# Causal mask for the second request's decay matrices: ScalarE seeds the PSUM banks and the segment matmul accumulates onto them

A Trainium2 kernel in raw Bass, reviewed for correctness before it was run.

## The reference

~~~python
import math
import jax, jax.numpy as jnp
from jax import lax
import numpy as np
D_MODEL = 1024
BATCH = 1
SEQ = 256
DEPTH = 2
DEC_BATCH = 1
DEC_SEQ = 256
PAST_LEN = 128
D_FF = 2816
CONF_WIDTH = D_MODEL
CONF_KERNEL = 31
SSD_EXPAND = 2
SSD_INNER = SSD_EXPAND * D_MODEL
SSD_HEAD_DIM = 64
SSD_HEADS = SSD_INNER // SSD_HEAD_DIM
SSD_GROUPS = 8
SSD_STATE = 128
SSD_CONV = 5
SSD_CHUNK = 128
SSD_CONV_DIM = SSD_INNER + 2 * SSD_GROUPS * SSD_STATE
N_IN = 2 * CONF_WIDTH + SSD_INNER + SSD_CONV_DIM + 2 * SSD_HEADS + 2 * D_MODEL
EPS = 1e-6
kernel_name = "hybrid_conformer_ssd_gated_encoder"
def _rms_norm(x, g):
    xf = x.astype(jnp.float32)
    y = xf * lax.rsqrt(jnp.mean(xf * xf, axis=-1, keepdims=True) + EPS)
    return (y * g.astype(jnp.float32)).astype(x.dtype)
def _layer_norm(x, g, b):
    xf = x.astype(jnp.float32)
    mu = jnp.mean(xf, axis=-1, keepdims=True)
    var = jnp.mean(jnp.square(xf - mu), axis=-1, keepdims=True)
    y = (xf - mu) * lax.rsqrt(var + EPS)
    return (y * g.astype(jnp.float32) + b.astype(jnp.float32)).astype(x.dtype)
def _gated_group_rms_norm(y, z, g):
    bsz, l, d = y.shape
    v = (y * jax.nn.silu(z)).astype(jnp.float32).reshape(bsz, l, SSD_GROUPS, d // SSD_GROUPS)
    v = v * lax.rsqrt(jnp.mean(v * v, axis=-1, keepdims=True) + EPS)
    return (v.reshape(bsz, l, d) * g.astype(jnp.float32)).astype(y.dtype)
def _swiglu(x, w_up, w_down):
    a, b = jnp.split(x @ w_up, 2, axis=-1)
    return (jax.nn.silu(a) * b) @ w_down
def _dwconv_centred(x, w, b):
    k = w.shape[0]
    y = lax.conv_general_dilated(
        x, w.astype(x.dtype)[:, None, :], window_strides=(1,),
        padding=[(k // 2, k // 2)], dimension_numbers=("NWC", "WIO", "NWC"),
        feature_group_count=x.shape[-1])
    return y + b.astype(x.dtype)
def _ssd_scan(x, dt, A, B, C):
    bsz, l, h, p = x.shape
    g, n = B.shape[-2:]
    r = h // g
    q = SSD_CHUNK
    c = l // q
    xc = x.reshape(bsz, c, q, g, r, p)
    dtc = dt.reshape(bsz, c, q, g, r)
    Bc = B.reshape(bsz, c, q, g, n)
    Cc = C.reshape(bsz, c, q, g, n)
    a = dtc * A.astype(jnp.float32).reshape(g, r)
    a_cum = jnp.cumsum(a, axis=2)
    xdt = xc.astype(jnp.float32) * dtc[..., None]
    seg = a_cum[:, :, :, None] - a_cum[:, :, None, :]
    tril = jnp.tril(jnp.ones((q, q), dtype=bool))[:, :, None, None]
    decay = jnp.exp(jnp.where(tril, seg, -jnp.inf))
    scores = jnp.einsum("bcign,bcjgn->bcijg", Cc, Bc).astype(jnp.float32)
    y_diag = jnp.einsum("bcijgr,bcjgrp->bcigrp", scores[..., None] * decay, xdt)
    decay_to_end = jnp.exp(a_cum[:, :, -1:] - a_cum)
    states = jnp.einsum("bcjgn,bcjgrp->bcgrpn", Bc.astype(jnp.float32),
                        xdt * decay_to_end[..., None])
    chunk_decay = jnp.exp(a_cum[:, :, -1])
    def step(s, inp):
        st, dec = inp
        return s * dec[..., None, None] + st, s
    s0 = jnp.zeros((bsz, g, r, p, n), jnp.float32)
    _, prev = lax.scan(step, s0, (jnp.moveaxis(states, 1, 0), jnp.moveaxis(chunk_decay, 1, 0)))
    prev = jnp.moveaxis(prev, 0, 1)
    y_off = jnp.einsum("bcign,bcgrpn->bcigrp", Cc.astype(jnp.float32), prev) * jnp.exp(a_cum)[..., None]
    return (y_diag + y_off).reshape(bsz, l, h, p).astype(x.dtype)
def _conformer_branch(p_glu, dw_w, dw_b, ln_g, ln_b, w_out):
    a, gate = jnp.split(p_glu, 2, axis=-1)
    v = a * jax.nn.sigmoid(gate)
    v = _dwconv_centred(v, dw_w, dw_b)
    v = jax.nn.silu(_layer_norm(v, ln_g, ln_b))
    return v @ w_out
def _ssd_branch(p_z, p_xbc, p_dt, conv_w, conv_b, dt_bias, A_log, D_skip, norm_g, w_out):
    bsz, l, _ = p_z.shape
    xbc = jax.nn.silu(_dwconv_centred(p_xbc, conv_w, conv_b))
    xs, Bm, Cm = jnp.split(xbc, [SSD_INNER, SSD_INNER + SSD_GROUPS * SSD_STATE], axis=-1)
    xs = xs.reshape(bsz, l, SSD_HEADS, SSD_HEAD_DIM)
    Bm = Bm.reshape(bsz, l, SSD_GROUPS, SSD_STATE)
    Cm = Cm.reshape(bsz, l, SSD_GROUPS, SSD_STATE)
    dt_raw = p_dt.astype(jnp.float32).reshape(bsz, l, 2, SSD_HEADS)
    dt = jax.nn.softplus(dt_raw + dt_bias.astype(jnp.float32))
    A = -jnp.exp(A_log.astype(jnp.float32))
    y_fwd = _ssd_scan(xs, dt[:, :, 0], A[0], Bm, Cm)
    flip = lambda t: jnp.flip(t, axis=1)
    y_bwd = flip(_ssd_scan(flip(xs), flip(dt[:, :, 1]), A[1], flip(Bm), flip(Cm)))
    y = y_fwd + y_bwd + xs * D_skip.astype(xs.dtype)[:, None]
    y = _gated_group_rms_norm(y.reshape(bsz, l, SSD_INNER), p_z, norm_g)
    return y @ w_out
def _trunk(x, ffn1_norm, ffn1_w_up, ffn1_w_down, mix_norm, w_in, gate_bias,
           conf_dw_w, conf_dw_b, conf_ln_g, conf_ln_b, conf_w_out,
           ssd_conv_w, ssd_conv_b, ssd_dt_bias, ssd_A_log, ssd_D, ssd_norm, ssd_w_out,
           w_o, ffn2_norm, ffn2_w_up, ffn2_w_down, final_norm):
    splits = [2 * CONF_WIDTH,
              2 * CONF_WIDTH + SSD_INNER,
              2 * CONF_WIDTH + SSD_INNER + SSD_CONV_DIM,
              2 * CONF_WIDTH + SSD_INNER + SSD_CONV_DIM + 2 * SSD_HEADS]
    for i in range(DEPTH):
        x = x + 0.5 * _swiglu(_rms_norm(x, ffn1_norm[i]), ffn1_w_up[i], ffn1_w_down[i])
        u = _rms_norm(x, mix_norm[i])
        proj = u @ w_in[i]
        p_glu, p_z, p_xbc, p_dt, p_gate = jnp.split(proj, splits, axis=-1)
        y_a = _conformer_branch(p_glu, conf_dw_w[i], conf_dw_b[i], conf_ln_g[i], conf_ln_b[i], conf_w_out[i])
        y_b = _ssd_branch(p_z, p_xbc, p_dt, ssd_conv_w[i], ssd_conv_b[i], ssd_dt_bias[i],
                          ssd_A_log[i], ssd_D[i], ssd_norm[i], ssd_w_out[i])
        g_a, g_b = jnp.split(jax.nn.sigmoid(p_gate + gate_bias[i]), 2, axis=-1)
        x = x + (g_a * y_a + g_b * y_b) @ w_o[i]
        x = x + 0.5 * _swiglu(_rms_norm(x, ffn2_norm[i]), ffn2_w_up[i], ffn2_w_down[i])
    return _rms_norm(x, final_norm)
def setup_inputs(seed: int = 0) -> dict:
    key = jax.random.key(seed)
    ks = jax.random.split(key, 32)
    f32 = jnp.float32
    nrm = lambda k, shape, s: jax.random.normal(k, shape, f32) * s
    gain = lambda k, shape: 1.0 + 0.02 * jax.random.normal(k, shape, f32)
    u_dt = jax.random.uniform(ks[20], (DEPTH, 2, SSD_HEADS), f32)
    dt0 = jnp.exp(u_dt * (math.log(0.1) - math.log(0.001)) + math.log(0.001))
    dt_bias = dt0 + jnp.log(-jnp.expm1(-dt0))
    A_log = jnp.log(jax.random.uniform(ks[21], (DEPTH, 2, SSD_HEADS), f32, minval=1.0, maxval=16.0))
    return {
        "x_prompt": jax.random.normal(ks[0], (BATCH, SEQ, D_MODEL), f32),
        "x_sample": jax.random.normal(ks[1], (DEC_BATCH, DEC_SEQ, D_MODEL), f32),
        "ffn1_norm": gain(ks[2], (DEPTH, D_MODEL)),
        "ffn1_w_up": nrm(ks[3], (DEPTH, D_MODEL, 2 * D_FF), D_MODEL ** -0.5),
        "ffn1_w_down": nrm(ks[4], (DEPTH, D_FF, D_MODEL), D_FF ** -0.5),
        "mix_norm": gain(ks[5], (DEPTH, D_MODEL)),
        "w_in": nrm(ks[6], (DEPTH, D_MODEL, N_IN), D_MODEL ** -0.5),
        "gate_bias": nrm(ks[7], (DEPTH, 2 * D_MODEL), 0.02),
        "conf_dw_w": nrm(ks[8], (DEPTH, CONF_KERNEL, CONF_WIDTH), CONF_KERNEL ** -0.5),
        "conf_dw_b": nrm(ks[9], (DEPTH, CONF_WIDTH), 0.02),
        "conf_ln_g": gain(ks[10], (DEPTH, CONF_WIDTH)),
        "conf_ln_b": nrm(ks[11], (DEPTH, CONF_WIDTH), 0.02),
        "conf_w_out": nrm(ks[12], (DEPTH, CONF_WIDTH, D_MODEL), CONF_WIDTH ** -0.5),
        "ssd_conv_w": nrm(ks[13], (DEPTH, SSD_CONV, SSD_CONV_DIM), SSD_CONV ** -0.5),
        "ssd_conv_b": nrm(ks[14], (DEPTH, SSD_CONV_DIM), 0.02),
        "ssd_dt_bias": dt_bias,
        "ssd_A_log": A_log,
        "ssd_D": 1.0 + 0.1 * jax.random.normal(ks[15], (DEPTH, SSD_HEADS), f32),
        "ssd_norm": gain(ks[16], (DEPTH, SSD_INNER)),
        "ssd_w_out": nrm(ks[17], (DEPTH, SSD_INNER, D_MODEL), SSD_INNER ** -0.5),
        "w_o": nrm(ks[18], (DEPTH, D_MODEL, D_MODEL), D_MODEL ** -0.5),
        "ffn2_norm": gain(ks[19], (DEPTH, D_MODEL)),
        "ffn2_w_up": nrm(ks[22], (DEPTH, D_MODEL, 2 * D_FF), D_MODEL ** -0.5),
        "ffn2_w_down": nrm(ks[23], (DEPTH, D_FF, D_MODEL), D_FF ** -0.5),
        "final_norm": gain(ks[24], (D_MODEL,)),
    }
def reference(x_prompt, x_sample, ffn1_norm, ffn1_w_up, ffn1_w_down, mix_norm, w_in, gate_bias,
              conf_dw_w, conf_dw_b, conf_ln_g, conf_ln_b, conf_w_out,
              ssd_conv_w, ssd_conv_b, ssd_dt_bias, ssd_A_log, ssd_D, ssd_norm, ssd_w_out,
              w_o, ffn2_norm, ffn2_w_up, ffn2_w_down, final_norm):
    params = (ffn1_norm, ffn1_w_up, ffn1_w_down, mix_norm, w_in, gate_bias,
              conf_dw_w, conf_dw_b, conf_ln_g, conf_ln_b, conf_w_out,
              ssd_conv_w, ssd_conv_b, ssd_dt_bias, ssd_A_log, ssd_D, ssd_norm, ssd_w_out,
              w_o, ffn2_norm, ffn2_w_up, ffn2_w_down, final_norm)
    y_prompt = _trunk(x_prompt, *params)
    y_sample = _trunk(x_sample, *params)
    return (y_prompt, y_sample)
_drawn_inputs = setup_inputs
def setup_inputs(seed=0):
    import zlib
    import numpy as np
    out = dict(_drawn_inputs(seed))
    spreads = {}
    factors = {'ffn1_norm': 4.079,
     'gate_bias': 8.0,
     'conf_dw_b': 3.501,
     'conf_ln_g': 27.127,
     'conf_ln_b': 28.727,
     'ssd_conv_b': 2.752,
     'ssd_norm': 19.461,
     'ffn2_norm': 5.839,
     'final_norm': 8.164}
    for name, (base, spread) in spreads.items():
        noise = np.random.default_rng([zlib.crc32(name.encode()), seed]).standard_normal(out[name].shape)
        drawn = base * np.exp(spread * noise) if base else spread * noise
        out[name] = __import__('jax').numpy.asarray(drawn.astype(out[name].dtype))
    for name, factor in factors.items():
        out[name] = (out[name] * factor).astype(out[name].dtype)
    return out
~~~

## The kernel before

This version passed the check below.

Parts that the change does not touch are left out, as marked.

~~~python
from contextlib import ExitStack
import concourse.bass as bass
from concourse import mybir
F32 = mybir.dt.float32
F32R = mybir.dt.float32r
ALU = mybir.AluOpType
ACT = mybir.ActivationFunctionType
P = 128
RING = 4
AHEAD = 3
EPS = 1e-6
BIG = 1e9
HEAD = 64
HPG = 4
TAPS = 5
def trunk(nc, io):
    x_prompt, x_sample = io["x_prompt"], io["x_sample"]
    SEQ, DM = x_prompt.shape[1:]
    DEPTH = io["w_in"].shape[0]
    FF = io["ffn1_w_down"].shape[1]
    DWK = io["conf_dw_w"].shape[1]
    HALO = DWK // 2
    T = 2 * SEQ
    KD = DM // P
    FT = FF // P
    NG = KD
    XT_ = 2 * KD
    NH = NG * HPG
    GF = HPG * HEAD
    NC = T // P
    CPR = SEQ // P
    assert T == 512 and CPR == 2 and DM == 1024 and DWK == 31
    C_A, C_GATE, C_Z = 0, DM, 2 * DM
    C_X = C_Z + 2 * DM
    C_B = C_X + 2 * DM
    C_C = C_B + DM
    C_DT = C_C + DM
    C_GA = C_DT + 2 * NH
    C_GB = C_GA + DM
    PARTS = [(0, 8), (8, 8), (16, FT - 16)]
    FFN_SLABS = 2 * FT + KD * len(PARTS)
    S_GROUP = FFN_SLABS
    S_GB = S_GROUP + 8 * NG
    S_GA = S_GB + KD
    S_SSDO = S_GA + KD
    S_CONF = S_SSDO + 2 * KD
    S_WO = S_CONF + KD
    S_FFN2 = S_WO + KD
    NSLAB = S_FFN2 + FFN_SLABS
    assert all(s % RING == 0 for s in (S_GROUP, S_SSDO, S_GB, S_GA, S_CONF, S_WO, S_FFN2, NSLAB))
    P_FFN1, P_MIX, P_FFN2, P_FIN = 0, KD, 2 * KD, 3 * KD
    P_LNG, P_LNB, P_DWB, P_SN = 4 * KD, 5 * KD, 6 * KD, 7 * KD
    P_CB = P_SN + XT_
    P_GBIAS = P_CB + 4 * KD
    P_DW = P_GBIAS + 2 * KD
    P_CW = P_DW + DWK * KD
    NPRM = P_CW + TAPS * 4 * KD
    BROWS = [P_DW, P, DWK * KD - P, P, TAPS * 4 * KD - P]
    PB = sum(BROWS[:-1])
    NCONST = 11 + 3 * DEPTH
    ND, NA = 19, 4
    NB = NC // 2
    EPR, EPG = 6, 12
    c_dram = nc.dram_tensor("conv_spill", [2, KD, P, SEQ], F32, kind="Internal").ap()
    y_dram = nc.dram_tensor("y_spill", [XT_, P, T], F32, kind="Internal").ap()
    kview = lambda w: w.rearrange("l (k p) f -> p (l k) f", p=P)
    W_UP = [kview(io["ffn1_w_up"]), kview(io["ffn2_w_up"])]
    W_DOWN = [kview(io["ffn1_w_down"]), kview(io["ffn2_w_down"])]
    W_IN, W_CONF, W_SSD, W_O = (kview(io[n]) for n in ("w_in", "conf_w_out", "ssd_w_out", "w_o"))
    with ExitStack() as ctx:
        def sb(name, shape, dt=F32, at=ctx):
            return at.enter_context(nc.sbuf_tensor(name, shape, dt))
        def sem(name):
            return ctx.enter_context(nc.semaphore(name))
# ... lines 75 to 120 left out
        with ExitStack() as s3:
            M = sb("M", [P, 2, 2, HPG, 2, P], at=s3)
        ga = sb("ga", [P, KD, T])
        with ExitStack() as s3:
# ... lines 125 to 128 left out
            R = sb("R", [P, 2, 2, HPG, P], F32R, at=s3)
            SC = sb("SC", [P, NC, SEQ], at=s3)
            LX = sb("LX", [P, NC, P], F32R, at=s3)
# ... lines 132 to 136 left out
        with ExitStack() as s3:
# ... lines 138 to 140 left out
            Q = sb("Q", [P, 2, NC, P], F32R, at=s3)
            Lr = sb("Lr", [P, 2, NC, P], F32R, at=s3)
            cacc = sb("cacc", [P, 2, T], at=s3)
            vp = sb("vp", [P, 2, 2, SEQ + 2 * HALO], at=s3)
            cwg = sb("cwg", [P, DWK], at=s3)
        mtmp = sb("mtmp", [P, 2, T])
        mu = sb("mu", [P, T])
        with ExitStack() as s4:
            yraw = sb("yraw", [P, 4, T], at=s4)
        cv = sb("cv", [P, KD, T])
        phi, plo = uhi, ulo
        bank = [ctx.enter_context(nc.psum_tensor(f"bank{i}", [P, 512], F32)) for i in range(8)]
        pool_passed, pe_passed, dve_passed = (sem(n) for n in "pool_passed pe_passed dve_passed".split())
        raw_in = [sem(f"raw_in{i}") for i in range(RING)]
        yr_in = [sem(f"yr_in{i}") for i in range(4)]
        hi_ready, lo_ready, slab_done = (
            sem(n) for n in "hi_ready lo_ready slab_done".split())
        consts_in, const_made, const_fix, x_in, prm_ps, prm2_ready, negA_exp, negA_ready = (
            sem(n) for n in "consts_in const_made const_fix x_in prm_ps prm2_ready negA_exp negA_ready".split())
        prm_ready, x_ps, x_done = (
            sem(n) for n in "prm_ready x_ps x_done".split())
        sq_ready, sq_added, stat_mm, lnr, r_ready, nt_ready, nhi_ready, u_ready = (
            sem(n) for n in "sq_ready sq_added stat_mm lnr r_ready nt_ready nhi_ready u_ready".split())
        ab_free, fa_ready, silu_ready, h_ready, hhi_ready, hlo_ready = (
            sem(n) for n in "ab_free fa_ready silu_ready h_ready hhi_ready hlo_ready".split())
        wd_in, wd_hi_ready, wd_lo_ready, dt_ps, dt_dve, dt_act, dtr_ps, dtr_ev, rt_ps, q_hi, d_hi = (
            sem(n) for n in "wd_in wd_hi_ready wd_lo_ready dt_ps dt_dve dt_act dtr_ps dtr_ev rt_ps q_hi d_hi".split())
        q_ready, l_hi, l_ready, ones_set, rs_ready = (
            sem(n) for n in "q_ready l_hi l_ready ones_set rs_ready".split())
        tg_ready, v_ready, v_out, pad_zero, pad_ready, cv_ready = (
            sem(n) for n in "tg_ready v_ready v_out pad_zero pad_ready cv_ready".split())
        conv_tap, mid_tap, bc_ready, z_ready, zcopied, xt_ps, sc_ps, xt_ready, sc_ready = (
            sem(n) for n in "conv_tap mid_tap bc_ready z_ready zcopied xt_ps sc_ps xt_ready sc_ready".split())
        seg_ps, e_ready, m_added, m_ready, y_ps, gate_mid, gated, xd_ready = (
            sem(n) for n in "seg_ps e_ready m_added m_ready y_ps gate_mid gated xd_ready".split())
        gsq, gsq_sum, gst_ps, gln, gr_ready, y2_ready, y_out = (
            sem(n) for n in "gsq gsq_sum gst_ps gln gr_ready y2_ready y_out".split())
        cw_ready, unit_tap_done, unit_done, c_out = (
            sem(n) for n in "cw_ready unit_tap_done unit_done c_out".split())
        yhi_ready, y_split, gate_ready, mix_b = (
            sem(n) for n in "yhi_ready y_split gate_ready mix_b".split())
        cv_in, cv_sum, mu_ps, mu_ready, d_ready, lsq, lsum, lst_ps, lln, lr_ready, n_ready, ns_ready = (
            sem(n) for n in "cv_in cv_sum mu_ps mu_ready d_ready lsq lsum lst_ps lln lr_ready n_ready ns_ready".split())
        chi_ready, c_split, ya_mid, mix_ready, mhi_ready, m_split = (
            sem(n) for n in "chi_ready c_split ya_mid mix_ready mhi_ready m_split".split())
        fin_ready, out_ps, out_ready, out_done = (
            sem(n) for n in "fin_ready out_ps out_ready out_done".split())
        block = ctx.enter_context(nc.Block())
        XL = 2 * KD * len(PARTS) + KD
        X_WO = KD * len(PARTS)
        TAP_SLICES = [(0, 8), (8, 14), (14, 18), (18, 23), (23, 25), (25, 25), (25, 29), (29, DWK)]
        C_EARLY = 5
        Y_SLICES = [(), (0, 1), (2, 3), (), (4, 5), (6, 7), (), ()]
        f32 = lambda ap: ap.bitcast(F32)
        chunk = lambda c: slice(c * P, (c + 1) * P)
        request = lambda r: slice(r * SEQ, (r + 1) * SEQ)
        def need(engine, semaphore, n):
            if n > 0:
                engine.wait_ge(semaphore, n)
        def stage_rows(row, n, block):
            return stage[row:row + n, :, :].rearrange("r (l b) p -> r l b p", b=5)[:, :, block, :]
        def gain(L, f, k):
            if f:
                return prm[:, P_FFN2 + k:P_FFN2 + k + 1]
            return prm2[:, bass.ds(L, 1), P_FFN1 + k:P_FFN1 + k + 1].rearrange("p l c -> p (l c)")
        @block.sync
        def _(sp):
            def load(s, slot, src):
# ... lines 209 to 259 left out
        def _(pool):
# ... lines 261 to 285 left out
            def group(L, g, ssd, norm):
                G = L * NG + g
# ... lines 288 to 297 left out
            for L in range(DEPTH):
# ... lines 299 to 302 left out
                for g in range(1, NG + 1):
                    group(L, g, True, g > 1)
                pool.wait_ge(gated, (L * NG + NG) * NB)
                pool.wait_ge(y_out, (L * NG + NG) * 16)
                for k in range(XT_):
# ... lines 308 to 321 left out
        def _(act):
            a_ = nc.scalar
            def split(s4, q):
                t = q + AHEAD
                act.wait_ge(raw_in[t % RING], s4 * 16 + 16 * (t // RING + 1))
                act.wait_ge(slab_done, s4 * 4 + (t + 1))
                a_.activation(whi[:, t % RING, :], wraw[:, t % RING, :], ACT.Copy).then_inc(hi_ready, 1)
            def square(N, x_base, k):
                act.wait_ge(x_done, x_base + k + 1)
# ... lines 331 to 343 left out
            for b, name in ((1, "conf_dw_w"), (3, "ssd_conv_w")):
                src = io[name].rearrange("l k (t p) -> (k t) l p", p=P)
                a_.dma_start(stage_rows(0, P, b), src[0:P]).then_inc(consts_in, 16)
                a_.dma_start(stage_rows(0, src.shape[0] - P, b + 1), src[P:]).then_inc(consts_in, 16)
            a_.dma_start(dall[:, :, :], io["ssd_D"].unsqueeze(0).broadcast_to([P, DEPTH, NH])).then_inc(consts_in, 16)
            for l in range(DEPTH):
                for j, name in enumerate(("ssd_dt_bias", "ssd_A_log")):
# ... lines 351 to 355 left out
            for l in range(DEPTH):
                act.wait_ge(prm_ps, 2 * l + 1)
                a_.activation(prm2[:, l, 0:PB], bank[2 + 2 * l][:, 0:PB], ACT.Copy).then_inc(prm2_ready, 1)
                act.wait_ge(prm_ps, 2 * l + 2)
                a_.activation(prm2[:, l, PB:NPRM], bank[3 + 2 * l][:, 0:NPRM - PB], ACT.Copy).then_inc(prm2_ready, 1)
            act.wait_ge(const_fix, 8)
            a_.activation(identr[:, :], ident[:, :], ACT.Copy).then_inc(prm2_ready, 1)
            a_.activation(never[:, :, :], neverf[:, :, :], ACT.Copy).then_inc(prm2_ready, 1)
            for half in range(2):
                rows = slice(half * HEAD, (half + 1) * HEAD)
                a_.activation(dskip[rows, :].rearrange("p (l t) -> p l t", l=DEPTH), dall[rows, :, half:NH:2], ACT.Copy).then_inc(prm2_ready, 1)
            a_.activation(negA[:, :], dtbA[:, 1, :], ACT.Exp).then_inc(negA_exp, 1)
            for t in range(AHEAD):
                act.wait_ge(raw_in[t], 16)
                a_.activation(whi[:, t, :], wraw[:, t, :], ACT.Copy).then_inc(hi_ready, 1)
            act.wait_ge(prm2_ready, 2 * DEPTH + 4)
            def split_and_square(s4, N, x_base):
# ... lines 373 to 381 left out
            def ffn(L, f, base):
                N = L * 3 + 2 * f
# ... lines 384 to 386 left out
                for k in range(KD):
                    act.wait_ge(x_done, xb + k + 1)
                    if k == 0:
                        act.wait_ge(slab_done, L * NSLAB + base + RING)
                    a_.activation(uhi[:, k, :], xf[:, k, :], ACT.Copy, scale=gain(L, f, k)).then_inc(nhi_ready, 1)
                square(N, xb, KD - 1)
                norm_root(N)
                s4 = L * (NSLAB // 4) + base // 4
                for part, (p0, n) in enumerate(PARTS):
                    with act.Fori(0, n // 2) as i:
                        for j in range(2):
                            PI = L * (2 * FT) + (f * FT + p0 + j) + i * 2
# ... lines 399 to 402 left out
                            act.wait_ge(h_ready, PI + 1)
                            a_.activation(hhi[:, bass.ds(i * 2 + j, 1), :], fb[:, j:j + 1, :], ACT.Copy).then_inc(hhi_ready, 1)
                    s4 = s4 + n // 2
                    if part == len(PARTS) - 1:
# ... lines 407 to 412 left out
            def dt_steps(L, t):
# ... lines 414 to 423 left out
                if t == 2:
                    act.wait_ge(dtr_ps, L + 1)
                    a_.activation(aT[:, :, :], bank[6][:, 0:2 * T // 4].rearrange("p (c x) -> p c x", c=NC), ACT.Copy).then_inc(dtr_ev, 1)
                if t == 3:
                    act.wait_ge(rt_ps, L + 1)
                    for b in range(2):
                        for d in range(2):
                            rows = slice(d * NH, (d + 1) * NH)
                            src = bank[2 + b][rows, :].rearrange("p (c d i) -> p c d i", c=2, d=2)[:, :, d, :]
                            a_.activation(Q[rows, d, 2 * b:2 * b + 2, :], src, ACT.Copy).then_inc(q_hi, 1)
                if t == 4:
                    act.wait_ge(dt_dve, L * ND + ND)
                    a_.activation(dhi[:, :, :], dc[:, :].rearrange("p (c i) -> p c i", c=NC), ACT.Copy).then_inc(d_hi, 1)
                    a_.activation(dxhi[:, :, :], dcx[:, :, :], ACT.Copy).then_inc(d_hi, 1)
                    for d in range(2):
                        rows = slice(d * NH, (d + 1) * NH)
                        high = slice((2 + d) * NH, (3 + d) * NH)
                        a_.activation(Lr[high, d, :, :], dc[rows, :].rearrange("p (c i) -> p c i", c=NC), ACT.Copy).then_inc(l_hi, 1)
                        a_.activation(LX[high, d:NC:2, :], dcx[rows, :, :], ACT.Copy).then_inc(l_hi, 1)
            def group(L, g, slabs, ssd, norm, gate=None):
                G = L * NG + g
# ... lines 445 to 451 left out
                def selected(r):
                    act.wait_ge(q_hi, L * 4 + 4)
                    act.wait_ge(q_ready, L * 4 + 4)
                    act.wait_ge(ones_set, L * 3 + 1)
                    need(act, seg_ps, H * EPG + r * EPR)
                    for d in range(2):
                        for h in range(HPG):
                            head = (g - 1) * HPG + h
                            a_.activation(R[:, d, :, h, :], f32(Q[:, d, 2 * r:2 * r + 2, :]), ACT.Copy,
                                          scale=selm[:, head:head + 1]).then_inc(rs_ready, 1)
                def decay(r, e):
                    act.wait_ge(seg_ps, H * EPG + r * EPR + e + 1)
                    if e == 0:
                        need(act, y_ps, H * 2 - 2 + r + 1)
                    if e in (0, 2):
                        dst, src = M[:, r, e // 2, :, e // 2, :], bank[2 + 2 * e]
                    elif e in (1, 3):
                        dst, src = bank[1 + 2 * e][:, :].rearrange("p (h i) -> p h i", h=HPG), bank[1 + 2 * e]
                    else:
                        dst, src = M[:, r, e - 4, :, 5 - e, :], bank[2 + 4 * (e - 4)]
                    a_.activation(dst, src[:, :].rearrange("p (h i) -> p h i", h=HPG), ACT.Exp).then_inc(e_ready, 1)
                for t in range(8):
                    if t == 0:
                        if norm:
                            act.wait_ge(gated, n * NB + NB)
                            need(act, gst_ps, n)
                            for j in range(2):
                                a_.activation(sq[:, j, :], yz[:, j, :], ACT.Square).then_inc(gsq, 1)
                        if ssd:
                            conv_silu(H, 2)
                            conv_silu(H, 3)
                            act.wait_ge(z_ready, H * 2 + 4)
                            need(act, gated, H * NB)
                            for j in range(2):
                                a_.activation(zcur[:, j, :], znew[:, j, :], ACT.Copy).then_inc(zcopied, 1)
                    if slabs or gate:
                        split(s4 + t // 4, t % 4)
                    if ssd and t == 0:
                        selected(0)
                    if gate:
                        step(t)
                        gate(t)
                    if slabs and t == 0:
                        step(0)
                        need(act, v_ready, G)
                        a_.activation(tg[:, :], bank[0][:, :], ACT.Tanh, scale=0.5).then_inc(tg_ready, 1)
                    if t == 0 and ssd:
                        need(act, m_ready, H * 4)
                        for r in range(2):
                            act.wait_ge(sc_ps, H * 2 + r + 1)
                            a_.activation(SC[:, 2 * r:2 * r + 2, :], bank[4 + r][:, :].rearrange("p (c f) -> p c f", c=2), ACT.Copy).then_inc(sc_ready, 1)
                        need(act, y_ps, H * 2)
                        for b in range(2):
                            act.wait_ge(xt_ps, H * 2 + b + 1)
                            a_.activation(xT[:, 2 * b:2 * b + 2, :], bank[2 + b][:, :].rearrange("p (c f) -> p c f", c=2),
                                          ACT.Copy).then_inc(xt_ready, 1)
                    if t == 1 and norm:
                        act.wait_ge(gst_ps, n + 1)
                        need(act, y2_ready, n * 2)
                        a_.activation(rbc[:, :], bank[4][:, :], ACT.Ln, scale=1.0 / GF, bias=eps_t[:, 0:1]).then_inc(gln, 1)
                        act.wait_ge(gln, n + 1)
                        a_.activation(rbc[:, :], rbc[:, :], ACT.Exp, scale=-0.5).then_inc(gr_ready, 1)
                    if ssd and t == 4:
                        act.wait_ge(y_out, H * 16 + 16)
                        for j in range(2):
                            a_.activation(yz[:, j, :], bc[:, 2 + j, :], ACT.Copy,
                                          scale=dskip[:, L * XT_ + g * 2 + (j - 2):L * XT_ + g * 2 + (j - 1)]).then_inc(xd_ready, 1)
                    if slabs and 2 <= t < 6:
                        step(t)
                        act.wait_ge(pad_zero, L * 2 + 2)
                        act.wait_ge(cv_ready, G * 4 + t - 1)
                        j = t - 2
                        if j >= 2:
                            need(act, xd_ready, G * 2)
                        col = [g + 2 * KD, g + 3 * KD, g * 2, g * 2 + 1][j]
                        mid = P_CW + TAPS // 2 * 4 * KD + col
# ... lines 528 to 531 left out
                        a_.activation(xpad[:, t % 2, :, 2:2 + SEQ], bank[t % 2][:, :].rearrange("p (r t) -> p r t", r=2),
                                      ACT.Copy).then_inc(pad_ready, 1)
                    if ssd and t in (1, 3):
                        for e in range(4):
                            decay(t // 2, e)
                    if ssd and t in (2, 4):
                        for e in range(4, EPR):
                            decay(t // 2 - 1, e)
                    if ssd and t == 2:
                        selected(1)
                    if slabs and t in (6, 7):
                        step(t)
                        if t == 6 and ssd:
                            act.wait_ge(zcopied, G * 2)
                        a_.activation(znew[:, t - 6, :], bank[t % 2][:, :], ACT.Silu).then_inc(z_ready, 1)
# ... lines 547 to 550 left out
            def y_hi(L, k):
                act.wait_ge(yr_in[k % 4], L * (XT_ // 4 * 16) + 16 * (k // 4 + 1))
                dst = hhi[:, k, :] if k < KD else phi[:, k - KD, :]
                a_.activation(dst, yraw[:, k % 4, :], ACT.Copy).then_inc(yhi_ready, 1)
            for L in range(DEPTH):
                ffn(L, 0, 0)
                act.wait_ge(wd_in, L * 16 + 16)
                a_.activation(wd_hi[:, :, :], wd_raw[:, :, :], ACT.Copy).then_inc(wd_hi_ready, 1)
                N = L * 3 + 1
                square(N, L * XL + X_WO, KD - 1)
                norm_root(N)
                for k in range(KD):
                    act.wait_ge(nt_ready, L * KD + k + 1)
                    a_.activation(uhi[:, k, :], sq[:, k % 2, :], ACT.Copy).then_inc(nhi_ready, 1)
                for g in range(NG):
                    group(L, g, True, g > 0, g > 1)
# ... lines 567 to 582 left out
                for i in range(KD // 2):
                    for q in range(4):
                        split(s4 + S_SSDO // 4 + i, q)
                    if i == 1:
                        act.wait_ge(mu_ps, L + 1)
                        a_.activation(mu[:, :], bank[6][:, :], ACT.Copy, scale=1.0 / DM).then_inc(mu_ready, 1)
                    if i == 1:
                        for k in range(KD):
# ... lines 591 to 604 left out
                for k in range(KD):
                    act.wait_ge(ns_ready, L * KD + k + 1)
                    a_.activation(hhi[:, k, :], cv[:, k, :], ACT.Copy).then_inc(chi_ready, 1)
                with act.Fori(0, KD // 4) as i:
                    for q in range(4):
                        split(s4 + S_CONF // 4 + i, q)
                        act.wait_ge(mix_ready, L * KD + i * 4 + q + 1)
                        m = bass.ds(i * 4 + q, 1)
                        a_.activation(uhi[:, m, :], mix[:, m, :], ACT.Copy).then_inc(mhi_ready, 1)
                split_and_square(s4 + S_WO // 4, L * 3 + 2, L * XL + X_WO + KD)
                ffn(L, 1, S_FFN2)
            square(3 * DEPTH, DEPTH * XL, KD - 1)
            norm_root(3 * DEPTH)
            for half in range(2):
                for c in range(NC):
                    act.wait_ge(out_ps, NC * half + c + 1)
                    a_.activation(o_tm[:, c, half * 512:(half + 1) * 512], bank[c][:, :], ACT.Copy).then_inc(out_ready, 1)
        @block.vector
        def _(dve):
# ... lines 624 to 663 left out
            def ffn(L, f, base):
                N = L * 3 + 2 * f
# ... lines 666 to 668 left out
                if f == 0:
                    src = prm2[:, bass.ds(L, 1), :]
                    v_.tensor_copy(prm[:, :].unsqueeze(1), src).then_inc(prm_ready, 1)
                    v_.tensor_scalar(hbias[:, :].unsqueeze(1), src[:, :, P_GBIAS:P_GBIAS + 2 * KD], 0.5, None, ALU.mult).then_inc(prm_ready, 1)
                    dve.wait_ge(prm_ready, L * 2 + 2)
                dve.wait_ge(r_ready, N + 1)
                dve.sem_inc(dve_passed, 1)
                s4 = L * (NSLAB // 4) + base // 4
                for part, (p0, n) in enumerate(PARTS):
                    with dve.Fori(0, n // 2) as i:
                        for j in range(2):
                            PI = L * (2 * FT) + (f * FT + p0 + j) + i * 2
# ... lines 681 to 705 left out
            def dt_steps(L, t):
# ... lines 707 to 729 left out
                if t == 3:
                    dve.wait_ge(dt_act, L * NA + 4)
                    dve.wait_ge(rt_ps, L + 1)
                    for b in range(2):
                        for d in range(2):
# ... lines 735 to 744 left out
                            v_.tensor_tensor(dcx[rows, b, :], dc[rows, chunk(2 * b + d)],
                                             cum[:, d, last:last + 1].broadcast_to([NH, P]), ALU.add).then_inc(dt_dve, 1)
                if t == 5:
                    dve.wait_ge(d_hi, L * 2 + 2)
# ... lines 749 to 758 left out
            def group(L, g, slabs, ssd, norm, gate=False):
                G = L * NG + g
# ... lines 761 to 763 left out
                def unit_tap(k):
                    src = vp[:, U % 2, :, k:k + SEQ]
                    dst = cacc[:, k % 2, :].rearrange("p (r t) -> p r t", r=2)
                    if k == 0:
                        need(dve, unit_tap_done, U * DWK)
                        w = prm[:, P_DW:P_CW].rearrange("p (k t) -> p k t", t=KD)[:, :, tile:tile + 1]
                        v_.tensor_scalar(cwg[:, :].unsqueeze(2), w, 0.5, None, ALU.mult).then_inc(cw_ready, 1)
                        dve.wait_ge(cw_ready, U + 1)
                        dve.wait_ge(v_ready, U + 1)
# ... lines 773 to 795 left out
                def both_ways(r):
                    for c in range(2):
                        dve.wait_ge(e_ready, H * EPG + r * EPR + 2 * c + 2)
                        part = M[:, r, c, :, c, :]
                        v_.tensor_tensor(part, part, bank[3 + 4 * c][:, :].rearrange("p (h i) -> p h i", h=HPG), ALU.add).then_inc(m_added, 1)
                def scored(r):
                    dve.wait_ge(sc_ready, H * 2 + r + 1)
                    for c in range(2):
                        dve.wait_ge(m_added, H * 4 + r * 2 + c + 1)
                        dve.wait_ge(e_ready, H * EPG + r * EPR + 5 + c)
                        part = M[:, r, c, :, :, :].rearrange("p h c i -> p h (c i)")
                        v_.tensor_tensor(part, part, SC[:, 2 * r + c, :].unsqueeze(1).broadcast_to([P, HPG, SEQ]), ALU.mult).then_inc(m_ready, 1)
                def gating(r):
                    dve.wait_ge(y_ps, H * 2 + r + 1)
                    dve.wait_ge(xd_ready, H * 2 + 2)
                    dve.wait_ge(zcopied, H * 2 + 2)
                    part = yz[:, :, request(r)]
                    v_.tensor_tensor(part, bank[4 + r][:, :].rearrange("p (j t) -> p j t", j=2), part, ALU.add).then_inc(gate_mid, 1)
                    dve.wait_ge(gate_mid, H * NB + r + 1)
                    v_.tensor_tensor(part, part, zcur[:, :, request(r)], ALU.mult).then_inc(gated, 1)
                for t in range(8):
                    if t == 1 and norm:
# ... lines 818 to 859 left out
            for L in range(DEPTH):
# ... lines 861 to 863 left out
                N = L * 3 + 1
# ... lines 865 to 876 left out
                v_.memset(f32(Q[2 * NH:P, :, :, :]), 1.0).then_inc(ones_set, 1)
                v_.memset(f32(Lr[0:2 * NH, :, :, :]), 1.0).then_inc(ones_set, 1)
                v_.memset(f32(LX[0:2 * NH, :, :]), 1.0).then_inc(ones_set, 1)
                for g in range(NG):
# ... lines 881 to 921 left out
                with dve.Fori(0, KD // 4) as i:
                    for q in range(4):
# ... lines 924 to 927 left out
                        v_.scalar_tensor_tensor(out=mtmp[:, q % 2:q % 2 + 1, :], in0=ga[:, m, :], scalar=1.0,
                                                in1=bank[q % 2][:, :].unsqueeze(1), op0=ALU.add, op1=ALU.mult).then_inc(ya_mid, 1)
                        dve.wait_ge(ya_mid, idx + 3)
                        dve.wait_ge(mix_b, idx + 1)
# ... lines 932 to 942 left out
        def _(pe):
            t_ = nc.tensor
            def three(out, slot, k0, nk, hi, lo, start, stop, at=0):
# ... lines 946 to 950 left out
                return ins
            def slab(s, q, out, hi, lo, nk=8, start=True, stop=True):
                pe.wait_ge(lo_ready, s + 1 + RING)
                three(out, q, 0, nk, hi, lo, start, stop).then_inc(slab_done, 1)
# ... lines 955 to 976 left out
            def stats(N):
                pe.wait_ge(sq_added, (N + 1) * (KD - 1) + 1)
                t_.matmul(bank[6][:, :], ones[:, :], acc[:, :], start=True, stop=True).then_inc(stat_mm, 1)
            def first_slab(s, q, out, hi, lo, ready, n, first=True, last=True, nk=KD):
                for k in range(nk):
                    pe.wait_ge(ready, n + k + 1)
# ... lines 983 to 986 left out
            def ffn(L, f, base):
                N = L * 3 + 2 * f
# ... lines 989 to 1006 left out
                        pe.wait_ge(x_done, xb + part * KD + q - 1)
                        slab(s + q, q, bank[4 + q % 2][:, :], hhi, hlo, nk=n)
                    with pe.Fori(1, KD // 4) as i:
                        for q in range(4):
                            pe.wait_ge(x_done, xb + part * KD + i * 4 + q - 1)
                            slab(s + i * 4 + q, q, bank[4 + q % 2][:, :], hhi, hlo, nk=n)
                    s = s + KD
            def dt_steps(L, t):
                if t == 2:
                    pe.wait_ge(dt_dve, L * ND + 11)
                    pe.sem_inc(pe_passed, 1)
                    for c in range(NC):
                        ins = t_.transpose(bank[6][:, c * 2 * NH:(c + 1) * 2 * NH], dtf[:, 1, chunk(c)], ident[0:2 * NH, 0:2 * NH])
                    ins.then_inc(dtr_ps, 1)
                if t == 3:
                    pe.wait_ge(dtr_ev, L + 1)
                    for c in range(NC):
                        ins = t_.matmul(bank[2 + c // 2][0:2 * NH, (c % 2) * 2 * P:(c % 2 + 1) * 2 * P], aT[:, c, :],
                                        ul[:, :, :].rearrange("p d i -> p (d i)"), start=True, stop=True)
                    ins.then_inc(rt_ps, 1)
            def group(L, g, slabs, ssd, norm, gate=None):
                G = L * NG + g
                H, n = G - 1, G - 2
                s = L * NSLAB + g * 8 + S_GROUP
                def heads(b):
                    return bank[b][:, :].rearrange("p (h i) -> p h i", h=HPG)
                def seg_diag(r):
                    pe.wait_ge(rs_ready, H * 16 + r * 8 + 8)
                    need(pe, m_added, H * 4 + r * 2)
                    need(pe, e_ready, H * EPG + r * EPR)
                    for c in range(2):
                        for d in range(2):
                            out = heads(2 + 4 * c + d)
                            t_.matmul(out, Lr[:, d, 2 * r + c, :], R[:, d, c, :, :], start=True, stop=False)
                            t_.matmul(out, identr[:, :], never[:, d, :].unsqueeze(1).broadcast_to([P, HPG, P]),
                                      start=False, stop=True).then_inc(seg_ps, 1)
                def seg_cross(r):
                    for c in range(2):
                        pe.wait_ge(e_ready, H * EPG + r * EPR + 2 * c + 1)
                        t_.matmul(heads(2 + 4 * c), LX[:, 2 * r + c, :], R[:, c, 1 - c, :, :], start=True, stop=True).then_inc(seg_ps, 1)
                def y_rows(r):
                    pe.wait_ge(m_ready, H * 4 + r * 2 + 2)
                    for j in range(2):
                        for c in range(2):
                            for half in range(2):
                                h = 2 * j + half
                                ins = t_.matmul(bank[4 + r][half * HEAD:(half + 1) * HEAD, j * SEQ:(j + 1) * SEQ],
                                                xT[:, 2 * r + c, h * HEAD:(h + 1) * HEAD],
                                                M[:, r, c, h, :, :].rearrange("p c i -> p (c i)"), start=c == 0, stop=c == 1)
                    ins.then_inc(y_ps, 1)
                if gate is None:
                    free = [(z_ready, G * 2 + 1), (z_ready, G * 2 + 2), (tg_ready, G + 1), (v_ready, G + 1),
                            (pad_ready, G * 4 + 3), (pad_ready, G * 4 + 4), (pad_ready, G * 4 + 5), (pad_ready, G * 4 + 6)]
                else:
                    free = [(gate_ready, L * 2 * KD + gate + t - 1) for t in range(8)]
                    if gate == 0:
                        free[0:2] = [(z_ready, G * 2 + 1), (z_ready, G * 2 + 2)]
                for t in range(8):
                    if (slabs and (ssd or t)) or gate is not None:
                        pe.wait_ge(*free[t])
                        slab(s + t, t % RING, bank[t % 2][:, :], uhi, ulo)
                    if slabs and not ssd:
                        dt_steps(L, t)
                    if t == 0 and ssd:
                        pe.wait_ge(bc_ready, H * 4 + 2)
                        need(pe, gated, H * NB)
                        for r in range(2):
                            for c in range(2):
                                ins = t_.matmul(bank[4 + r][:, c * SEQ:(c + 1) * SEQ], bc[:, 0, chunk(2 * r + c)], bc[:, 1, request(r)],
                                                start=True, stop=True)
                            ins.then_inc(sc_ps, 1)
                        pe.wait_ge(bc_ready, H * 4 + 4)
                        need(pe, e_ready, H * EPG)
                        need(pe, m_added, H * 4)
                        for c in range(NC):
                            for j in range(2):
                                ins = t_.transpose(bank[2 + c // 2][:, (c % 2) * GF + j * P:(c % 2) * GF + (j + 1) * P],
                                                   bc[:, 2 + j, chunk(c)], ident[:, :])
                            if c % 2:
                                ins.then_inc(xt_ps, 1)
                    if t == 1 and norm:
                        pe.wait_ge(gsq_sum, n + 1)
                        if ssd:
                            pe.wait_ge(sc_ready, H * 2 + 1)
                        t_.matmul(bank[4][:, :], ones[:, :], sq[:, 0, :], start=True, stop=True).then_inc(gst_ps, 1)
                    if t == 1 and ssd:
                        pe.wait_ge(xt_ready, H * 2 + 2)
                        pe.wait_ge(l_hi, L * 4 + 4)
# ... lines 1095 to 1109 left out
            for L in range(DEPTH):
# ... lines 1111 to 1129 left out
                for i in range(KD // 2):
# ... lines 1131 to 1141 left out
                    if i == 1:
                        pe.wait_ge(cv_sum, (L + 1) * (KD - 1))
                        t_.matmul(bank[6][:, :], ones[:, :], acc[:, :], start=True, stop=True).then_inc(mu_ps, 1)
                    if i == 2:
                        pe.wait_ge(lsum, (L + 1) * (KD - 1))
                        t_.matmul(bank[7][:, :], ones[:, :], acc[:, :], start=True, stop=True).then_inc(lst_ps, 1)
                pe.wait_ge(gate_ready, L * 2 * KD + 2 * KD)
                first_slab(s + S_CONF, 0, bank[0][:, :], hhi, hlo, c_split, L * KD)
# ... lines 1150 to 1166 left out
_INS = ["x_prompt", "x_sample", "ffn1_norm", "ffn1_w_up", "ffn1_w_down", "mix_norm", "w_in", "gate_bias",
# ... lines 1168 to 1170 left out
def kernel(**inputs):
# ... lines 1172 to 1177 left out
    for name in _INS:
        a = _np.ascontiguousarray(inputs[name])
        arrays[f"in_{name}"] = a
        io[name] = nc.dram_tensor(f"in_{name}", a.shape, _mybir.dt.from_np(a.dtype), kind="ExternalInput").ap()
    for i, name in enumerate(("x_prompt", "x_sample")):
        a = arrays[f"in_{name}"]
        io[f"out_{i}"] = nc.dram_tensor(f"out_{i}", a.shape, _mybir.dt.from_np(a.dtype), kind="ExternalOutput").ap()
# ... lines 1185 to 1188 left out
~~~

## The change

For the second request of each SSD group, the change takes the mask off TensorE. ScalarE copies the `never` mask into the four segment banks ahead of time, and the segment matmul then adds onto it with `start=False`. This saves four identity matmuls per group. A new semaphore, `mask_set`, hands each bank from ScalarE to TensorE, and the first request keeps the old two-matmul form.

~~~diff
--- before.py
+++ after.py
@@ -170,10 +170,10 @@
         tg_ready, v_ready, v_out, pad_zero, pad_ready, cv_ready = (
             sem(n) for n in "tg_ready v_ready v_out pad_zero pad_ready cv_ready".split())
         conv_tap, mid_tap, bc_ready, z_ready, zcopied, xt_ps, sc_ps, xt_ready, sc_ready = (
             sem(n) for n in "conv_tap mid_tap bc_ready z_ready zcopied xt_ps sc_ps xt_ready sc_ready".split())
-        seg_ps, e_ready, m_added, m_ready, y_ps, gate_mid, gated, xd_ready = (
-            sem(n) for n in "seg_ps e_ready m_added m_ready y_ps gate_mid gated xd_ready".split())
+        seg_ps, mask_set, e_ready, m_added, m_ready, y_ps, gate_mid, gated, xd_ready = (
+            sem(n) for n in "seg_ps mask_set e_ready m_added m_ready y_ps gate_mid gated xd_ready".split())
         gsq, gsq_sum, gst_ps, gln, gr_ready, y2_ready, y_out = (
             sem(n) for n in "gsq gsq_sum gst_ps gln gr_ready y2_ready y_out".split())
         cw_ready, unit_tap_done, unit_done, c_out = (
             sem(n) for n in "cw_ready unit_tap_done unit_done c_out".split())
@@ -485,8 +485,14 @@
                             for j in range(2):
                                 a_.activation(zcur[:, j, :], znew[:, j, :], ACT.Copy).then_inc(zcopied, 1)
                     if slabs or gate:
                         split(s4 + t // 4, t % 4)
+                    if ssd and t == 3:
+                        act.wait_ge(m_added, H * 4 + 2)
+                        for c in range(2):
+                            for d in range(2):
+                                a_.activation(bank[2 + 4 * c + d][:, :].rearrange("p (h i) -> p h i", h=HPG),
+                                              f32(never[:, d, :]).unsqueeze(1).broadcast_to([P, HPG, P]), ACT.Copy).then_inc(mask_set, 1)
                     if ssd and t == 0:
                         selected(0)
                     if gate:
                         step(t)
@@ -1036,8 +1042,13 @@
                     need(pe, e_ready, H * EPG + r * EPR)
                     for c in range(2):
                         for d in range(2):
                             out = heads(2 + 4 * c + d)
+                            if r:
+                                pe.wait_ge(mask_set, H * 4 + 2 * c + d + 1)
+                                t_.matmul(out, Lr[:, d, 2 * r + c, :], R[:, d, c, :, :], start=False, stop=True,
+                                          skip_group_check=True).then_inc(seg_ps, 1)
+                                continue
                             t_.matmul(out, Lr[:, d, 2 * r + c, :], R[:, d, c, :, :], start=True, stop=False)
                             t_.matmul(out, identr[:, :], never[:, d, :].unsqueeze(1).broadcast_to([P, HPG, P]),
                                       start=False, stop=True).then_inc(seg_ps, 1)
                 def seg_cross(r):
~~~

## The check

The check is the build for the chip, then a run in the instruction-level simulator with its race detector on. The run must end, and the outputs must be finite and agree with the reference within bounds. The ways it can end:

A. it passes
B. a data race: two accesses to the same memory (SBUF, PSUM or DRAM) that nothing orders, a PSUM bank conflict among them
C. a semaphore race: a wait that different increments can meet, or an increment or clear that is not ordered with a wait and can change what the wait sees
D. deadlock or hang: instructions wait on each other for ever, whether the build finds the cycle, the simulator stops, or the run times out
E. NaN or inf turns up in an output or on the way
F. wrong values: finite, but they differ from the reference by more than the check allows
G. a read of memory that was never written or still holds another tile's data, or an access out of bounds
H. the build refuses the kernel: no space, an operand or instruction that the hardware rules do not allow, or a check of the builder such as low-precision accumulation
I. the chip stops the program with an error

## The review, before the run

**Accumulating onto a ScalarE seed.** The PSUM page of the Trainium skill says ScalarE writes leave the written-bits alone, and a matmul without `first_mm` adds only where the bit is set. The seeded banks are `2 + 4 * c + d`, that is 2, 3, 6 and 7.
- For r=0, each bank gets a `start=True` matmul over 128 partitions and 512 columns.
- `seg_cross(0)` rewrites banks 2 and 6 in full.
- Slabs use 0 and 1, statistics use 4, and `y_rows` uses 4 and 5.

All bits are therefore set, and the sum is mask plus segment as before. `skip_group_check=True` covers the missing opener.

**Counts.** `mask_set` rises by 4 per group, and the wait is `H * 4 + 2 * c + d + 1`. H runs without gaps over both layers, because ssd groups are g=1..NG. `seg_ps` still rises by 4 + 2 per request, so `EPR` and `EPG` hold.

**TensorE against the mask.** TensorE fills banks in the order ScalarE seeds them, one wait per bank. The later `decay(1, e)` waits on `seg_ps`. Safe.

**Mask against VectorE.** `both_ways(0)` reads banks 3 and 7. `act.wait_ge(m_added, H * 4 + 2)` covers both reads. It also covers the in-place exponentials e=1 and e=3, since VectorE waited for `e_ready` +2 and +4. Safe.

**Mask against TensorE's earlier writes.** e=4 and e=5 wait for `seg_ps` +5 and +6, so `seg_cross(0)` has finished. Safe.

**Mask against ScalarE's own reads.** This place deserves the least trust.
- `decay(0, 4)` reads bank 2 and `decay(0, 5)` reads bank 6, both at t=2. The mask writes those banks at t=3 on the same engine.
- Those two reads raise `e_ready` to H*12+5 and H*12+6. The new block never waits for these values.
- The `m_added` wait implies only `e_ready` +4.
- `selected(1)` waits for `seg_ps`, which shows that TensorE wrote, not that ScalarE finished reading.
- `split` at t=3 waits for the slab of t=2, which does not depend on e=4 or e=5.
- TensorE does wait for `e_ready` +6 in `seg_diag(1)`, but the mask on ScalarE waits for nothing that TensorE issues behind that wait.

Only program order on ScalarE separates the read from the write. Elsewhere this kernel puts a semaphore on just this pattern. `act.wait_ge(zcopied, G * 2)` guards `znew`, which ScalarE itself read. `need(act, xd_ready, G * 2)` appears to guard `bc` against ScalarE's read a few lines above. `need(dve, unit_tap_done, U * DWK)` appears to do the same for `cwg` on VectorE. Such self-waits suggest that the detector does not count engine order as completion.

One escape remains. If VectorE runs `both_ways(0)` after its low-part step for t=3, the chain through `hi_ready` would order the pair. Those lines are not shown. `both_ways(0)` can run once e=0..3 are done at t=1, so t=2 is likelier.

**Deadlock.** ScalarE now waits for `m_added` before `step(3)`. This hangs if VectorE needs something that ScalarE raises after that wait, such as the t=3 `pad_ready`, before `both_ways(0)`. `both_ways(0)` needs only `e_ready` +4 from t=1, so this is unlikely. TensorE's slab 3 and `seg_diag(1)` do not come before anything the mask needs.

**Shapes and dtypes.** The output is fp32 in PSUM and the source is a stride-0 broadcast of `f32(never[:, d, :])`, giving [128, 4, 128] on both sides. Legal.

**Numerics.** The mask values are those the identity matmul carried, and adding 0 or a huge negative is unchanged. No unwritten bytes are read.

**The repair** is `act.wait_ge(e_ready, H * EPG + EPR)` before the four copies.

Chances: A 0.36, B 0.47, C 0.01, D 0.06, E 0.02, F 0.04, G 0.01, H 0.03, I 0.00.

Forecast: B

## The result

The version failed with a data race.

~~~text
RaceCondition: Single-core race (core 0)
WRITE(bank2) without proper synchronization with prior op READ(bank2) which is Activation instruction #241, but this WRITE is only synchronized with Activation instructions through #237.
Prior Instruction I-1874 : ACT Activation wait:S[seg_ps]>=5 out=[dt.float32@M_set+128:[[4096, 128], [256, 4], [1, 128]]] in=[dt.float32@bank2_set:[[512, 128], [1, 512]], 0, 1, 0] func=ActivationFunctionType.Exp  update:S[e_ready]++1
Current Instruction I-1893 : ACT Activation wait:S[m_added]>=2 out=[dt.float32@bank2_set:[[512, 128], [1, 512]]] in=[dt.float32@never_set:[[256, 128], [0, 4], [1, 128]], 0, 1, 0] func=ActivationFunctionType.Copy  update:S[mask_set]++1
~~~

## The repair

A later version passed the same check. Against the failing version:

~~~diff
--- before.py
+++ after.py
@@ -482,18 +482,19 @@
                             conv_silu(H, 3)
                             act.wait_ge(z_ready, H * 2 + 4)
                             need(act, gated, H * NB)
                             for j in range(2):
                                 a_.activation(zcur[:, j, :], znew[:, j, :], ACT.Copy).then_inc(zcopied, 1)
                     if slabs or gate:
                         split(s4 + t // 4, t % 4)
                     if ssd and t == 3:
                         act.wait_ge(m_added, H * 4 + 2)
+                        act.wait_ge(e_ready, H * EPG + EPR)
                         for c in range(2):
                             for d in range(2):
                                 a_.activation(bank[2 + 4 * c + d][:, :].rearrange("p (h i) -> p h i", h=HPG),
                                               f32(never[:, d, :]).unsqueeze(1).broadcast_to([P, HPG, P]), ACT.Copy).then_inc(mask_set, 1)
                     if ssd and t == 0:
                         selected(0)
                     if gate:
                         step(t)
                         gate(t)
~~~

## Why

**The fault.** The change gives banks 2, 3, 6 and 7 a new first writer for the second request. Before, TensorE opened each of these banks in `seg_diag(1)`, behind `need(pe, e_ready, H * EPG + r * EPR)`. With r=1 that is H*12+6, meaning all six exponentials of the first request have finished. After the change, ScalarE writes the mask into the bank first, and its only new wait is `act.wait_ge(m_added, H * 4 + 2)`. The old guard still stands in TensorE, where it no longer orders the bank's first write.

**What the new wait reaches.** `m_added` reaches H*4+2 when `both_ways(0)` has handled c=0 and c=1. For c=1, VectorE waited for `e_ready` at H*12+4, which is e=0 to e=3. This covers the reads of banks 3 and 7, and the first reads of banks 2 and 6. It does not cover e=4 and e=5, which read the cross segments from `bank[2 + 4 * (e - 4)]`, that is banks 2 and 6, and raise `e_ready` to H*12+5 and H*12+6.

**The message.** The prior instruction waits for `seg_ps` at 5. `decay` waits for `H * EPG + r * EPR + e + 1`, so this is H=0, r=0, e=4. Its output `M_set+128` with step 256 fits `M[:, 0, 0, :, 1, :]`, and its input is bank 2. The current instruction waits for `m_added` at 2, so H=0, and writes `bank2_set` from `never_set`: the mask copy with c=0, d=0. In code order the read is at t=2 and the write at t=3, both on ScalarE. The detector does not take that order as proof that the read has finished. It credits the write with ScalarE instructions through #237, while the read is #241. Some lines between e=3 and e=4 are left out, so #237 is not counted out here; that it is e=3 fits the waits.

**The repair.** One line, `act.wait_ge(e_ready, H * EPG + EPR)`, cures it. For H=0 the value is 6, which only e=0 to e=5 of the first request can produce, because the exponentials of the second request come later in ScalarE's code, at t=3 and t=4. The increments are earlier in ScalarE's own code (t=1 and t=2), so the wait cannot deadlock on itself. The wait is for completion increments of the reads, so it is a real order and not a muted check. It covers bank 6 as well; a wait for +5 alone would leave e=5 open (not run).

The line `act.wait_ge(m_added, H * 4 + 2)` stays necessary, since VectorE's reads of banks 3 and 7 are ordered by it and not by `e_ready`.

**Not involved.** The TensorE side of the change is the same in the version that passed: the `mask_set` waits, `start=False`, `stop=True` and `skip_group_check=True`. Accumulating onto the ScalarE seed therefore gave accepted values in the simulator. That seed is not 0, so it depends on the written-bits that the first request's full-bank matmuls leave set.

**Not settled.** The run stopped at bank 2. That bank 6 has the same unordered read follows from the waits shown, but no run shows it.

## On a chip

Nothing shown proves harm on a chip. ScalarE's queue is strict FIFO by the PSUM page of the Trainium skill, and for H=0 the code puts at least ten ScalarE activations between the read and the write (e=5, eight in `selected(1)`, one in `split`), so the write would hardly overtake the read. No page measures a ScalarE write after its own read without a wait, so this rests on the code and on inference.

## The review in hindsight

The forecast was right, with the cause, the reported bank (one of the two it named) and the repair line. The deciding step was arithmetic: e=4 and e=5 raise `e_ready` to "H*12+5 and H*12+6", while "The `m_added` wait implies only `e_ready` +4."

The second deciding step was reading the kernel's own habits. Waits such as `act.wait_ge(zcopied, G * 2)`, where ScalarE waits for its own copies, suggested that engine order alone does not satisfy the detector. The message confirms this for ScalarE, since both instructions are ScalarE activations.

The review left one escape open, that `both_ways(0)` might run late enough to order the pair through `hi_ready`. Those lines are left out above, so it could only be weighed; the message shows that no such chain ordered the pair. The review also saw that `seg_diag(1)` still waits for `e_ready` +6 and that this wait does not protect the mask write. It could have said outright that this was the old bank guard, left behind on TensorE when the first write moved to ScalarE.

## What to carry to other kernels

When a change gives a buffer or PSUM bank a new first writer, list every wait the old first writer had, and every earlier access that its own engine's order covered, and check that the new first writer is ordered after each of those readers and writers. Count the value of each semaphore that a transitive wait really implies, because a wait on a consumer may cover only some of the readers. Under this race detector, a ScalarE read and a later ScalarE write of the same bytes still need a completion wait, direct or through a chain, or an explicit drain between them.
